# A change to a kernel

A Trainium2 kernel in raw Bass for eight cores. Each change is traced through the code before it is run; then its result is given, and at the end why.

## The inputs

From the reference program:

~~~python
D_MODEL = 2048
BATCH = 1
SEQ = 256
DEPTH = 1
NSA_HEADS = 16
NSA_KV_HEADS = 4
NSA_Q_PER_KV = NSA_HEADS // NSA_KV_HEADS
NSA_HEAD_DIM = 128
CMP_BLOCK = 32
CMP_STRIDE = 16
SLC_BLOCK = 64
SLC_TOP = 16
WINDOW = 512
Q_BLOCK = 128
ROPE_THETA = 500000.0
ROPE_DIM = NSA_HEAD_DIM // 4
SSM_D_INNER = D_MODEL
SSM_HEAD_DIM = 64
SSM_HEADS = SSM_D_INNER // SSM_HEAD_DIM
SSM_GROUPS = 4
SSM_HEADS_PER_GROUP = SSM_HEADS // SSM_GROUPS
SSM_STATE = 128
SSM_CONV = 4
SSM_CHUNK = 128
SSM_CONV_CH = SSM_D_INNER + 2 * SSM_GROUPS * SSM_STATE
PEER_HEADS = 8
PEER_N_KEYS = 128
PEER_N_EXPERTS = PEER_N_KEYS * PEER_N_KEYS
PEER_D_KEY = 256
PEER_TOPK = 16
TOKEN_BLOCK = 128
Q_COLS = NSA_HEADS * NSA_HEAD_DIM
KV_COLS = 3 * 2 * NSA_KV_HEADS * NSA_HEAD_DIM
NSA_GATE_COLS = 3 * NSA_HEADS
Z_COLS = SSM_D_INNER
XBC_COLS = SSM_CONV_CH
DT_COLS = SSM_HEADS
MERGE_COLS = 2 * D_MODEL
IN_SIZES = (Q_COLS, KV_COLS, NSA_GATE_COLS, Z_COLS, XBC_COLS, DT_COLS, MERGE_COLS)
EPS = 1e-6
~~~

The reference program's inputs, by name, type and shape, before any split over the cores:

~~~text
x: float32 [1, 256, 2048]
attn_norm: float32 [1, 2048]
w_in: float32 [1, 2048, 14416]
gate_bias: float32 [1, 2, 2048]
nsa_cmp_pos: float32 [1, 2, 32, 128]
nsa_cmp_w1: float32 [1, 2, 4096, 128]
nsa_cmp_b1: float32 [1, 2, 128]
nsa_cmp_w2: float32 [1, 2, 128, 128]
ssm_conv_w: float32 [1, 4, 3072]
ssm_conv_b: float32 [1, 3072]
ssm_dt_bias: float32 [1, 32]
ssm_a_log: float32 [1, 32]
ssm_d: float32 [1, 32]
ssm_norm: float32 [1, 2048]
w_branch_nsa: float32 [1, 2048, 2048]
w_branch_ssm: float32 [1, 2048, 2048]
w_out: float32 [1, 2048, 2048]
ffn_norm: float32 [1, 2048]
peer_w_q: float32 [1, 2048, 2048]
peer_sub_keys: float32 [1, 8, 2, 128, 128]
peer_u: float32 [1, 16384, 2048]
peer_v: float32 [1, 16384, 2048]
final_norm: float32 [2048]
~~~

## The kernel

This version passes the check below. Parts that the changes do not touch are left out, as marked.

~~~python
from contextlib import ExitStack
import numpy as np
import concourse.bass as bass
from concourse import mybir
from concourse.alu_op_type import AluOpType as ALU
ACT = mybir.ActivationFunctionType
AX = mybir.AxisListType
F32 = mybir.dt.float32
F32R = mybir.dt.float32r
U32 = mybir.dt.uint32
I32 = mybir.dt.int32
P = 128
CORES = 8
D = 2048
KT = D // P
S = 256
ST = S // P
OWN = S // CORES
OWN_AT = S - OWN
J = P // OWN
COLS = D // J
EPS = 1e-6
NEG = -1e30
FLOOR = -3.0e38
HEADS, GROUPS, HD = 16, 4, 128
R = HEADS // GROUPS
SCALE = HD ** -0.5
CB, CS = 32, 16
NC = S // CS - CB // CS + 1
GN = GROUPS * NC
ROPE = HD // 4
THETA = 500000.0
SH, SHG, SPD = 32, 8, 64
CONV = 4
X_T, B_T = 16, 4
PH, NKEY, TOPK = 8, 128, 16
PASSES = PH // J
EXPERTS = PASSES * TOPK
PIECE = 2048
SLOTS = 9
SMALL = SH + 3 * HEADS
AFTER_X = 10
C_IDENT, C_ONES, C_TRI, C_SAME, C_IOTA, C_EYE = 0, P, 2 * P, 3 * P, 4 * P, 4 * P + 16
C_END = C_EYE + OWN
T_MASK, T_CB, T_C01, T_TRI, T_QCOS, T_QSIN = 0, S, S + NC, S + 2 * NC, S + 2 * NC + ST * OWN, \
    S + 2 * NC + ST * OWN + ROPE // 2
T_END = T_QSIN + ROPE // 2
V_AN, V_CW, V_CBI, V_B1, V_POS, V_DTB, V_AL, V_D, V_W2 = 0, 16, 112, 136, 138, 202, 234, 266, 298
V_END = V_W2 + 2 * P
O_SN, O_FFN, O_FIN, O_X = range(4)
def stream_order():
    of = lambda kind, n=KT: [(kind, i) for i in range(n)]
    def spread_over(heavy, light):
        out, taken = [], 0
        for n, piece in enumerate(heavy):
            upto = (n + 1) * len(light) // len(heavy)
            out += [piece] + light[taken:upto]
            taken = upto
        return out
# ... lines 60 to 64 left out
STREAM = stream_order()
AT = {piece: n for n, piece in enumerate(STREAM)}
N_STREAM = len(STREAM)
HEAVY = [piece for piece in STREAM if piece[0] in ("cmpk", "cmpv", "slck", "wink", "v", "b", "x")]
FEATURE = ["cmpk", "cmpv", "slck", "wink", "b", "x"]
OWN_PRODUCTS = ["q", "z", "mg0", "c", "mg1", "bn", "bs", "wo", "wqa", "wqb"]
LAST = {"q": 15, "z": 15, "mg0": 15, "c": 3, "mg1": 15, "bn": 15, "bs": 15, "wo": 15, "wqa": 7, "wqb": 7}
READ_BY = {"q": ("q_raw", 1), "z": ("z_ready", 1), "mg0": ("gate_ready", 1), "c": ("c_kept", 1), "mg1": ("gate_ready", 2),
           "bn": ("bn_gated", 1), "bs": ("bs_gated", 1), "wo": ("x2_ready", 1)}
FIRST_OUT = {"cmpk": 0, "cmpv": 4, "slck": 8, "wink": 12, "v": 16, "b": 20, "x": 24}
K_AT = {"cmpk": 0, "slck": 4, "wink": 8, "cmpv": 12}
def shape_constants():
    r = np.arange(P)
    keep = np.zeros((P, C_END), np.float32)
    keep[:, C_IDENT:C_IDENT + P] = np.eye(P)
    keep[:, C_ONES:C_ONES + P] = 1
    keep[:, C_TRI:C_TRI + P] = r[:, None] <= r[None, :]
    keep[:, C_SAME:C_SAME + P] = r[:, None] % OWN == r[None, :] % OWN
    keep[:, C_IOTA:C_IOTA + 16] = np.arange(16)[None, :]
    t = np.arange(OWN)
    keep[:, C_EYE:C_EYE + OWN] = r[:, None] + (ST - 1) * P == OWN_AT + t[None, :]
    return keep
def core_tables(core):
# ... lines 88 to 97 left out
    for st in range(ST):
        at = r[:, None] + st * P
# ... lines 100 to 103 left out
    key_table = np.concatenate([np.tile(np.cos(ang), (2, 1)), np.concatenate([-np.sin(ang), np.sin(ang)])], axis=1)
    own = ang[:, OWN_AT:].T
    table[:, T_QCOS:T_QCOS + half] = np.tile(np.cos(own), (J, 1))
    table[:, T_QSIN:T_QSIN + half] = np.tile(np.sin(own), (J, 1))
    return table, key_table.astype(np.float32)
class Steps:
    def __init__(self, eng, sem):
        self.eng, self.sem, self.n = eng, sem, 0
    def mark(self, ins):
        self.n += 1
        ins.then_inc(self.sem, 1)
    def wait(self):
        self.eng.wait_ge(self.sem, self.n)
    def __call__(self, ins):
        self.mark(ins)
        self.wait()
    def apart(self, ins):
        self(ins)
        self.eng.nop(nofuse=True)
def build(nc, a):
    with ExitStack() as ctx:
        def sb(name, n, dt=F32, stack=ctx):
            return stack.enter_context(nc.sbuf_tensor(name + "_sb", [P, n], dt))
        def sem(name):
            return ctx.enter_context(nc.semaphore(name))
# ... lines 129 to 144 left out
        q_row, z_row, g0_row, g1_row, sq_row = (sb(n, COLS) for n in ("q_row", "z_row", "g0_row", "g1_row", "sq_row"))
        c_pre = q_row[:, 0:S]
        qT = sb("qT", 512)
        oT = qT
        late_rows = late[:, 0:4 * COLS]
        x2_row, h2_row, fT = (late[:, n * COLS:(n + 1) * COLS] for n in (4, 5, 6))
        kc, vc = sb("kc", GN), sb("vc", GROUPS * HD)
        dtT = conv_buf[:, 0:S]
        hid_row, hid = xs_buf[:, 0:P], xs_buf[:, P:P + 2 * GN]
        const, table, par = sb("const", C_END), sb("table", T_END), sb("par", V_END)
        dt_s = sb("dt_s", 64 * 9)
        key_table, blocks = sb("key_table", 2 * S), sb("blocks", P)
        stat = sb("stat", 160)
        pick = sb("pick", 4 * OWN)
        gate = sb("gate", 64)
        expert = sb("expert", EXPERTS, I32)
        dot, act_row, choice_gate = sb("dot", EXPERTS), sb("act_row", EXPERTS), sb("choice_gate", EXPERTS)
        bank = [ctx.enter_context(nc.psum_tensor(f"bank{i}", [P, 512], F32)) for i in range(8)]
        ident, ones, tri, same = (const[:, c:c + P] for c in (C_IDENT, C_ONES, C_TRI, C_SAME))
        iota16 = const[:, C_IOTA:C_IOTA + 16]
        own_eye = const[:, C_EYE:C_EYE + OWN]
        own_tri = table[:, T_TRI:T_TRI + ST * OWN]
        def own_par(k):
            return late_rows[:, k * COLS:(k + 1) * COLS]
        def slot_ap(n, width=PIECE):
            at = (n % SLOTS) * PIECE
            return ring[:, at:at + width]
        bias_rows = {"mg0": g0_row[0:J, :], "mg1": g1_row[0:J, :]}
# ... lines 173 to 175 left out
        probs = [tok[:, b * 512:(b + 1) * 512] for b in range(2)]
        probs_T = [tok[:, 1024 + b * 512:1024 + (b + 1) * 512] for b in range(2)]
        cmp_probs, cmp_probs_T = tok[:, 2048:2048 + GN], tok[:, 2112:2112 + GROUPS * P]
        def sq_sum(c):
            return mT[:, (4 + c) * S:(5 + c) * S]
        def rot_tmp(n):
            return tok[0:ROPE, (n % 2) * 512:(n % 2 + 1) * 512]
        h_rep = kT[:, 0:D]
        top = kT[:, D:2 * D]
        sub_keys = vtok
        landed = [sem(f"landed{k}") for k in range(SLOTS)]
        gathered = [sem(f"gathered{k}") for k in range(SLOTS)]
        piece_used = sem("piece_used")
        hi_ready, lo_ready = sem("hi_ready"), sem("lo_ready")
        tile_kept = sem("tile_kept")
        v_step, a_step = sem("v_step"), sem("a_step")
        x_in = [sem(f"x_in{c}") for c in range(4)]
        E = {}
        def ev(name):
            if name not in E:
                E[name] = sem(name)
            return E[name]
        block = ctx.enter_context(nc.Block())
        def out_of(kind, i):
            return FIRST_OUT[kind] + i
        def own_no(kind):
            return OWN_PRODUCTS.index(kind)
        def lo_ap(n):
            at = (n % SLOTS) * PIECE
            return ring_lo[:, at:at + PIECE]
        def hi_of(m):
            return w_hi[:, (m % 2) * PIECE:(m % 2 + 1) * PIECE]
        def wait_used(eng, kind, i):
            eng.wait_ge(piece_used, AT[kind, i] + 1)
        def wait_product(eng, kind):
            wait_used(eng, kind, LAST[kind])
        def own_bank(kind):
            return bank[2 + own_no(kind) % 2]
# ... lines 214 to 216 left out
        gathers.append(("v", EXPERTS - 1))
        def gather_no(kind, e):
            return N_STREAM + gathers.index((kind, e))
        def gather_round(n):
            return (n - N_STREAM) // SLOTS + 1
        @block.sync
        def _(sp):
            for c in range(4):
                sp.dma_start(tok[:, c * 1024:(c + 1) * 1024], a["x_T"][:, c * 1024:(c + 1) * 1024]).then_inc(x_in[c], 16)
            for n, (kind, i) in enumerate(STREAM):
                if n >= SLOTS:
                    sp.wait_ge(piece_used, n - SLOTS + 1)
                width = KT * SMALL if kind == "small" else PIECE
                sp.dma_start(slot_ap(n, width), a[kind][i]).then_inc(landed[n % SLOTS], 16)
            sp.wait_ge(ev("out_ready"), 1)
            sp.dma_start(a["out"], h2_row).then_inc(ev("stored"), 16)
            sp.wait_ge(ev("stored"), 16)
        @block.tensor
        def _(pe):
            def use_piece(n):
                pe.wait_ge(landed[n % SLOTS], 16 * (n // SLOTS + 1))
            def wait_bank_read(o):
                if 2 <= o < FIRST_OUT["b"] + 2:
                    pe.wait_ge(tile_kept, o - 1)
                elif o >= 2:
                    pe.wait_ge(ev("conv"), o - 1 - FIRST_OUT["b"])
# ... lines 243 to 274 left out
            def own_h(k):
                return h_end[:, k * 64 + 64 - OWN:(k + 1) * 64]
            def wait_own_bank_read(kind):
                if own_no(kind) >= 2:
                    name, count = READ_BY[OWN_PRODUCTS[own_no(kind) - 2]]
                    pe.wait_ge(ev(name), count)
            def own_piece(n, kind, i, lhs, per=1):
                b, w, cols = own_bank(kind), slot_ap(n), COLS // per
                use_piece(n)
                if i == 0:
                    wait_own_bank_read(kind)
                for k in range(per):
                    kt = i * per + k
                    for j in range(J):
                        at = k * J * cols + j * cols
                        mm = pe.matmul(b[j * OWN:(j + 1) * OWN, 0:cols], lhs(kt), w[:, at:at + cols],
                                       start=(kt == 0), stop=(kt == KT - 1 and kind not in bias_rows))
                mm.then_inc(piece_used, 1)
            def add_bias(kind):
                pe.wait_ge(ev("bias_in"), 48)
                for j in range(J):
                    mm = pe.matmul(own_bank(kind)[j * OWN:(j + 1) * OWN, :], blocks[0:J, j * OWN:(j + 1) * OWN],
                                   bias_rows[kind], start=False, stop=True)
                mm.then_inc(ev("biased"), 1)
            def spread_norms():
                pe.wait_ge(ev("norms_in"), 16)
                pe.wait_ge(ev("conv"), B_T + X_T)
                pe.wait_ge(ev("m_ready"), ST)
                for n in range(3):
                    pe.matmul(bank[(0, 1, 6)[n]][:, :], blocks[0:J, :], norm_rows[:, n * COLS:(n + 1) * COLS], start=True, stop=True)\
                      .then_inc(ev("norm_spread"), 1)
            def from_rows(x):
                return lambda kt: x[:, (kt % J) * P + (kt // J) * OWN:(kt % J) * P + (kt // J + 1) * OWN]
            def turn_rows(x, out, done, n=J):
                for i in range(n):
                    mm = pe.transpose(out[:, i * P:(i + 1) * P], x[:, i * P:(i + 1) * P], ident)
                mm.then_inc(done, 1)
            def c_piece(n, i):
                b, w = own_bank("c"), slot_ap(n)
                use_piece(n)
                if i == 0:
                    wait_own_bank_read("c")
                for k in range(4):
                    kt = i * 4 + k
                    for u in range(2):
                        mm = pe.matmul(b[u * 64:(u + 1) * 64, 0:S], h_end[:, kt * 64:(kt + 1) * 64],
                                       w[:, k * 512 + u * S:k * 512 + (u + 1) * S],
                                       start=(kt == 0), stop=(kt == KT - 1))
                mm.then_inc(piece_used, 1)
# ... lines 324 to 337 left out
            def w1_piece(n, m):
                w = slot_ap(n)
                use_piece(n)
                if m == 0:
                    pe.wait_ge(ev("placed"), 2)
                for l in range(8):
                    at = m * 8 + l
                    for c in range(2):
                        mm = pe.matmul(bank[7][c * 64:c * 64 + GN, 0:P], placed[c][:, at * GN:(at + 1) * GN],
                                       w[:, (l * 2 + c) * P:(l * 2 + c + 1) * P], start=(at == 0), stop=(at == CB - 1))
                mm.then_inc(piece_used, 1)
            def turn_hidden():
                pe.wait_ge(ev("hid_kept"), 2)
                pe.transpose(bank[6][:, 0:P], hid_row[:, :], ident).then_inc(ev("hid_turned"), 1)
            def compress_out():
                pe.wait_ge(ev("hid_ready"), 2)
                w2 = par[:, V_W2:V_W2 + 2 * P]
                pe.matmul(bank[7][:, 0:GN], w2[:, 0:P], hid[:, 0:GN], start=True, stop=True).then_inc(ev("kc_done"), 1)
                for g in range(GROUPS):
                    mm = pe.matmul(bank[6][0:NC, g * P:(g + 1) * P], hid[:, GN + g * NC:GN + (g + 1) * NC],
                                   w2[:, P:2 * P], start=True, stop=True)
                mm.then_inc(ev("vc_done"), 1)
            def q_group(g):
                return qT[:, g * P:(g + 1) * P]
            def cmp_scores():
                pe.wait_ge(ev("q_kept"), 1)
                pe.wait_ge(ev("kc_kept"), 1)
                pe.wait_ge(ev("vc_kept"), 1)
                for g in range(GROUPS):
                    mm = pe.matmul(bank[7][:, g * NC:(g + 1) * NC], q_group(g), kc[:, g * NC:(g + 1) * NC],
                                   start=True, stop=True)
                mm.then_inc(ev("cmp_scores"), 1)
            def scores(g):
                pe.wait_ge(ev("k_roped"), 6)
                if g >= 2:
                    pe.wait_ge(ev("scored"), g - 1)
                for b in range(2):
                    at = (K_AT[("slck", "wink")[b]] + g) * S
                    mm = pe.matmul(bank[4 + g % 2][:, b * S:(b + 1) * S], q_group(g), kT[:, at:at + S],
                                   start=True, stop=True)
                mm.then_inc(ev("scores"), 1)
            def turn_cmp_probs():
                pe.wait_ge(ev("cmp_probs"), 1)
                for g in range(GROUPS):
                    mm = pe.transpose(bank[6][0:NC, g * P:(g + 1) * P], cmp_probs[:, g * NC:(g + 1) * NC], ident)
                mm.then_inc(ev("cmp_turned"), 1)
            def turn_probs(g):
                pe.wait_ge(ev("probs"), g + 1)
                if g == 0:
                    pe.wait_ge(ev("cmp_probs_kept"), 1)
                else:
                    pe.wait_ge(ev("probs_kept"), g)
                turn_rows(probs[g % 2], bank[6], ev("probs_turned"))
            def attend(g):
                pe.wait_ge(ev("probs_kept"), g + 1)
                pe.wait_ge(tile_kept, FIRST_OUT["b"])
                o, pt = bank[7][:, g * P:(g + 1) * P], probs_T[g % 2]
                for b in range(2):
                    for st in range(ST):
                        at = (b * ST + st) * 512 + g * P
                        pe.matmul(o, vtok[:, at:at + P], pt[:, (b * ST + st) * P:(b * ST + st + 1) * P],
                                  start=(b + st == 0), stop=False)
                pe.matmul(o, vc[0:NC, g * P:(g + 1) * P], cmp_probs_T[0:NC, g * P:(g + 1) * P], start=False, stop=True)\
                  .then_inc(ev("attended"), 1)
            def turn_dt():
                pe.wait_ge(ev("dt_kept"), 1)
                for st in range(ST):
                    mm = pe.matmul(bank[4][:, st * SH:(st + 1) * SH], dtT[:, st * P:(st + 1) * P], same[:, 0:SH],
                                   start=True, stop=True)
                mm.then_inc(ev("dt_turned"), 1)
            def decay_sums():
                pe.wait_ge(ev("dta_ready"), 1)
                dta = dt_s[:, 64:128]
                pe.matmul(bank[4][:, 64:96], tri, dta[:, 0:SH], start=True, stop=True)
                pe.matmul(bank[4][:, 96:128], ones, dta[:, 0:SH], start=True, stop=False)
                pe.matmul(bank[4][:, 96:128], tri, dta[:, SH:2 * SH], start=False, stop=True).then_inc(ev("acs_sum"), 1)
            def own_decay_sums():
                pe.wait_ge(ev("own_sums"), 1)
                pe.wait_ge(ev("gates"), 1)
                for half in range(2):
                    mm = pe.matmul(bank[5 + half][:, :], ones, own_sums[:, half * 512:(half + 1) * 512], start=True, stop=True)
                mm.then_inc(ev("own_acs"), 1)
            def turn_c():
                pe.wait_ge(ev("c_kept"), 1)
                pe.wait_ge(ev("scored"), GROUPS)
                for v in range(2):
                    mm = pe.transpose(bank[4][:, v * P:(v + 1) * P], c_pre[:, v * P:(v + 1) * P], ident)
                mm.then_inc(ev("c_turned"), 1)
            def c_times_b():
                pe.wait_ge(ev("b_silu"), B_T)
                pe.wait_ge(ev("c_silu"), 1)
                pe.wait_ge(ev("probs_kept"), GROUPS)
                for st in range(ST):
                    for g in range(GROUPS):
                        mm = pe.matmul(bank[6][:, (st * GROUPS + g) * OWN:(st * GROUPS + g + 1) * OWN],
                                       bT[:, g * S + st * P:g * S + (st + 1) * P], c_T[:, g * OWN:(g + 1) * OWN],
                                       start=True, stop=True)
                mm.then_inc(ev("cb_done"), 1)
            def turn_x(i):
                pe.wait_ge(ev("x_silu"), i + 1)
                if i == 0:
                    pe.wait_ge(ev("c_conv_in"), 1)
                if i >= 2:
                    pe.wait_ge(ev("x_kept"), i - 1)
                for st in range(ST):
                    mm = pe.transpose(bank[4 + i % 2][:, st * P:(st + 1) * P],
                                      xs_buf[:, (i % 2) * S + st * P:(i % 2) * S + (st + 1) * P], ident)
                mm.then_inc(ev("x_turned"), 1)
            def ssm_out():
# ... lines 447 to 457 left out
                mm.then_inc(ev("y_done"), 1)
            def join_rows(x, out, done):
                pe.matmul(out[:, 0:1], same, x, start=True, stop=True).then_inc(done, 1)
            pe.wait_ge(ev("const_in"), 16)
            for c in range(4):
# ... lines 463 to 561 left out
                    pe.wait_ge(ev("sub_keys_in"), 16)
                else:
                    pe.wait_ge(ev("key_scores_kept"), s)
                for c in range(2):
                    for j in range(J):
                        at = ((s * J + j) * 2 + c) * NKEY
                        mm = pe.matmul(bank[5][j * OWN:(j + 1) * OWN, c * NKEY:(c + 1) * NKEY],
                                       qT[:, c * P + j * OWN:c * P + (j + 1) * OWN], sub_keys[:, at:at + NKEY],
                                       start=True, stop=True)
                mm.then_inc(ev("key_scores"), 1)
            pe.wait_ge(ev("h_rep_kept"), J)
            for j in range(J):
                pe.matmul(bank[0][j * OWN:(j + 1) * OWN, :], ident[:, j * OWN:(j + 1) * OWN], x2_row, start=True, stop=False)
            for e in range(EXPERTS):
                n = gather_no("v", e)
                pe.wait_ge(gathered[n % SLOTS], 16 * gather_round(n))
                pe.wait_ge(ev("picked"), e + 1)
                for j in range(J):
                    mm = pe.matmul(bank[0][j * OWN:(j + 1) * OWN, :], pick[:, (e % 4) * OWN:(e % 4 + 1) * OWN],
                                   slot_ap(n)[:, j * COLS:(j + 1) * COLS], start=False, stop=(e == EXPERTS - 1))
                mm.then_inc(ev("v_used"), 1)
            pe.wait_ge(ev("x3_sq"), 1)
            join_rows(stat[:, 0:1], bank[6], ev("x3_sum"))
        @block.gpsimd
        def _(pool):
            pool.wait_ge(ev("sq_ready"), 4)
            pool.dma_start(blocks[0:J, :], a["blocks"]).then_inc(ev("bias_in"), 16)
            for n, kind in enumerate(bias_rows):
                pool.dma_start(bias_rows[kind], a["row_par"][:, n * COLS:(n + 1) * COLS]).then_inc(ev("bias_in"), 16)
            for c in range(4):
                pool.wait_ge(ev("h_ready"), c + 1)
                pool.tensor_copy(h_end[:, c * 256:(c + 1) * 256].rearrange("p (k t) -> p k t", k=4),
                                 tok[:, c * 1024:(c + 1) * 1024].rearrange("p (k t) -> p k t", k=4)[:, :, S - 64:S])\
                    .then_inc(ev("h_end"), 1)
            wait_used(pool, "x", X_T - 1)
            pool.dma_start(norm_rows, a["row_par"][:, 2 * COLS:]).then_inc(ev("norms_in"), 16)
            pool.dma_start(own_par(O_X), a["own_x"]).then_inc(ev("own_x_in"), 16)
            pool.wait_ge(ev("m_ready"), ST)
            pool.dma_start(sub_keys[:, :], a["sub_keys"]).then_inc(ev("sub_keys_in"), 16)
            for m, (kind, e) in enumerate(gathers):
                n = N_STREAM + m
                if kind == "u" and e % TOPK == 0:
                    pool.wait_ge(ev("expert_ready"), e // TOPK + 1)
                if m < SLOTS:
                    pool.wait_ge(piece_used, n - SLOTS + 1)
                else:
                    last_kind, last = gathers[m - SLOTS]
                    pool.wait_ge(ev("u_used" if last_kind == "u" else "v_used"), last + 1)
                pool.indirect_dma_start(slot_ap(n), None, a["peer_" + kind],
                                        bass.IndirectOffsetOnAxis(ap=expert[:, e:e + 1], axis=0))\
                    .then_inc(gathered[n % SLOTS], 16)
        @block.scalar
        def _(act):
            st = Steps(act, a_step)
            act.dma_start(par[:, :], a["par"]).then_inc(ev("par_in"), 16)
            act.dma_start(const[:, :], a["const"]).then_inc(ev("const_in"), 16)
            def copy(out, x):
                return act.activation(out, x, ACT.Copy)
            def root(src, count):
                act.wait_ge(ev(src), count)
                act.activation(stat[:, 2:3], stat[:, 1:2], ACT.Sqrt).then_inc(ev(src + "_root"), 1)
            for c in range(4):
                act.wait_ge(x_in[c], 16)
# ... lines 625 to 630 left out
            def split_hi(m):
                n = AT[HEAVY[m]]
                act.wait_ge(landed[n % SLOTS], 16 * (n // SLOTS + 1))
                if m >= 2:
                    wait_used(act, *HEAVY[m - 2])
                copy(hi_of(m), slot_ap(n)).then_inc(hi_ready, 1)
            split_hi(0)
            for c in range(4):
                act.wait_ge(ev("h_ready"), c + 1)
                copy(h_hi[:, c * 1024:(c + 1) * 1024], tok[:, c * 1024:(c + 1) * 1024]).then_inc(ev("h_hi"), 1)
            def keep_dt():
                wait_used(act, "small", 0)
                copy(dtT[:, :], bank[6][:, 0:S]).then_inc(ev("dt_kept"), 1)
                act.activation(gate[:, 0:12], bank[5][:, 0:12], ACT.Sigmoid).then_inc(ev("gates"), 1)
            def keep_tile(kind, i):
                wait_used(act, kind, i)
                if out_of(kind, i) == 0:
                    act.wait_ge(ev("x_sum"), 1)
                at = (K_AT[kind] + i) * S
                copy(kT[:, at:at + S], bank[out_of(kind, i) % 2][:, 0:S]).then_inc(tile_kept, 1)
            def keep_values(b):
                wait_used(act, "v", 4 * b + 3)
                for t in range(ST):
                    copy(vtok[:, (b * ST + t) * 512:(b * ST + t + 1) * 512], bank[t][:, :]).then_inc(tile_kept, 1)
            def silu_b(g):
                act.wait_ge(ev("conv"), g + 1)
                act.activation(bT[:, g * S:(g + 1) * S], conv_buf[:, (g % 2) * S:(g % 2 + 1) * S], ACT.Silu)\
                   .then_inc(ev("b_silu"), 1)
            def silu_x(i):
                act.wait_ge(ev("conv"), B_T + i + 1)
                if i >= 2:
                    act.wait_ge(ev("x_turned"), i - 1)
                act.activation(xs_buf[:, (i % 2) * S:(i % 2 + 1) * S],
                               conv_buf[:, ((B_T + i) % 2) * S:((B_T + i) % 2 + 1) * S], ACT.Silu)\
                   .then_inc(ev("x_silu"), 1)
            def keep_x(i):
                act.wait_ge(ev("x_turned"), i + 1)
                copy(tok[:, :].rearrange("p (s f) -> p s f", s=ST)[:, :, i * P:(i + 1) * P],
                     bank[4 + i % 2][:, 0:S].rearrange("p (s f) -> p s f", s=ST)).then_inc(ev("x_kept"), 1)
            def exp_scores(g):
                act.wait_ge(ev("scored"), g + 1)
                for b in range(2):
                    part = probs[g % 2][:, b * S:(b + 1) * S]
                    act.activation(part, part, ACT.Exp, bias=stat[:, 16 + g * 2 + b:17 + g * 2 + b],
                                   accum_out=stat[:, 32 + g * 2 + b:33 + g * 2 + b]).then_inc(ev("exps"), 1)
            def keep_probs(g):
                act.wait_ge(ev("probs_turned"), g + 1)
                if g >= 2:
                    act.wait_ge(ev("attended"), g - 1)
                copy(probs_T[g % 2], bank[6][:, :]).then_inc(ev("probs_kept"), 1)
            def gate_of(kind, row, n):
                act.wait_ge(ev("biased"), n)
                act.activation(row, own_bank(kind)[:, :], ACT.Sigmoid).then_inc(ev("gate_ready"), 1)
            def keep_norms():
                for n in range(3):
                    act.wait_ge(ev("norm_spread"), n + 1)
                    copy(own_par(n), bank[(0, 1, 6)[n]][:, :]).then_inc(ev("norm_kept"), 1)
            for n, (kind, i) in enumerate(STREAM[:AT["bs", 0]]):
                if (kind, i) in HEAVY[:-1]:
# ... lines 690 to 737 left out
                elif (kind, i) == ("v", 7):
                    act.wait_ge(ev("cmp_scored"), 1)
                    for g in range(GROUPS):
                        part = cmp_probs[:, g * NC:(g + 1) * NC]
                        act.activation(part, part, ACT.Exp, bias=stat[:, 48 + g:49 + g],
                                       accum_out=stat[:, 56 + g:57 + g]).then_inc(ev("cmp_exps"), 1)
                    exp_scores(0)
                elif (kind, i) == ("b", 0):
# ... lines 746 to 784 left out
            for j in range(J):
                act.wait_ge(ev("h_rep"), j + 1)
                copy(h_rep[:, j * COLS:(j + 1) * COLS], bank[(0, 1, 6, 7)[j]][:, :]).then_inc(ev("h_rep_kept"), 1)
            for s, kind in enumerate(("wqa", "wqb")):
                wait_product(act, kind)
# ... lines 790 to 793 left out
                copy(qT[:, 0:2 * P], bank[4][:, 0:2 * P]).then_inc(ev("pqT_kept"), 1)
                if s == 0:
                    act.wait_ge(ev("choice_in"), 1)
                    act.activation(choice_gate[:, 0:TOPK], choice_gate[:, 0:TOPK], ACT.Exp).then_inc(ev("choice_exp"), 1)
            for e in range(EXPERTS):
                if e == EARLY:
                    act.wait_ge(ev("choice_in"), 2)
                    act.activation(choice_gate[:, TOPK:2 * TOPK], choice_gate[:, TOPK:2 * TOPK], ACT.Exp)\
                       .then_inc(ev("choice_exp"), 1)
                act.wait_ge(ev("u_used"), e + 1)
                act.activation(act_row[:, e:e + 1], dot[:, e:e + 1], ACT.Gelu).then_inc(ev("acted"), 1)
            act.activation(stat[:, 5:6], ones[:, 0:1], ACT.Sqrt)
            act.wait_ge(ev("v_used"), EXPERTS)
            act.activation(sq_row[:, :], bank[0][:, :], ACT.Square, accum_out=stat[:, 0:1]).then_inc(ev("x3_sq"), 1)
            root("x3_var", 1)
        @block.vector
        def _(v):
            st = Steps(v, v_step)
            def inverse_root(var, root, tmp, out):
                st(v.reciprocal(out, root))
                st(v.tensor_tensor(tmp, out, out, ALU.mult))
                st(v.tensor_tensor(tmp, tmp, var, ALU.mult))
                st(v.tensor_scalar(tmp, tmp, -0.5, 1.5, ALU.mult, ALU.add))
                st(v.tensor_tensor(out, out, tmp, ALU.mult))
            def row_rstd(total, n, name):
                v.tensor_scalar(stat[:, 1:2], total, 1.0 / n, EPS, ALU.mult, ALU.add).then_inc(ev(name), 1)
                v.wait_ge(ev(name), 1)
                v.wait_ge(ev(name + "_root"), 1)
                inverse_root(stat[:, 1:2], stat[:, 2:3], stat[:, 3:4], stat[:, 4:5])
# ... lines 823 to 832 left out
            v.wait_ge(ev("x_sum"), 1)
            v.tensor_scalar(mT[:, 0:S], bank[7][:, 0:S], 1.0 / D, EPS, ALU.mult, ALU.add).then_inc(ev("x_var"), 1)
            v.wait_ge(ev("x_var"), 1)
            v.wait_ge(ev("x_root"), 1)
            r1 = mT[:, 3 * S:4 * S]
            inverse_root(mT[:, 0:S], mT[:, S:2 * S], mT[:, 2 * S:3 * S], r1)
            def split_h(c):
                v.wait_ge(ev("h_hi"), c + 1)
                at = slice(c * 1024, (c + 1) * 1024)
                v.tensor_tensor(h_lo[:, at], tok[:, at], h_hi[:, at].bitcast(F32), ALU.subtract).then_inc(ev("h_lo"), 1)
            def split_lo(m):
                n = AT[HEAVY[m]]
                v.wait_ge(hi_ready, m + 1)
                v.tensor_tensor(lo_ap(n), slot_ap(n), hi_of(m).bitcast(F32), ALU.subtract).then_inc(lo_ready, 1)
            for c in range(4):
                x = tok[:, c * 1024:(c + 1) * 1024].rearrange("p (k t) -> p k t", k=4)
# ... lines 849 to 857 left out
            def dt_bias():
                v.wait_ge(ev("dt_turned"), 1)
                st(v.tensor_tensor(by_tile(dt), by_tile(bank[4][:, 0:64]),
                                   par[:, V_DTB:V_DTB + SH].unsqueeze(1).broadcast_to([P, ST, SH]), ALU.add))
                st(v.tensor_scalar(s_, dt, -1.0, None, ALU.mult))
                v.tensor_tensor(mag, dt, s_, ALU.max).then_inc(ev("dt_in"), 1)
# ... lines 864 to 879 left out
            def running_sums():
                v.wait_ge(ev("acs_sum"), 1)
                v.tensor_copy(acs, bank[4][:, 64:128]).then_inc(ev("acs_kept"), 1)
                v.wait_ge(ev("acs_kept"), 1)
                v.wait_ge(ev("k_roped"), 2)
                v.tensor_tensor(heads(own_sums, 0), over_own(acs, ST - 1), own_eye.unsqueeze(1).broadcast_to([P, SH, OWN]),
                                ALU.mult).then_inc(ev("own_sums"), 1)
            def heads(x, t):
                return x[:, t * SH * OWN:(t + 1) * SH * OWN].rearrange("p (h t) -> p h t", h=SH)
            def over_own(x, t):
                return x[:, t * SH:(t + 1) * SH].unsqueeze(2).broadcast_to([P, SH, OWN])
            def segments():
                v.wait_ge(ev("own_acs"), 1)
                for t in range(ST):
# ... lines 894 to 902 left out
                    half = mT[:, t * SH * OWN:(t + 1) * SH * OWN]
                    v.tensor_scalar(half, half, 0.0, None, ALU.min).then_inc(ev("seg_ready"), 1)
            def decay_times_dt():
                for t in range(ST):
                    v.wait_ge(ev("decay"), t + 1)
                    st(v.tensor_tensor(heads(mT, t), heads(mT, t), over_own(dt, t), ALU.mult))
            def rope_k(n):
# ... lines 910 to 925 left out
                st(v.tensor_tensor(two(k), two(k), over(key_table[0:ROPE, 0:S]), ALU.mult))
                v.tensor_tensor(k, k, other, ALU.add).then_inc(ev("k_roped"), 1)
            def place(c):
                src = K_AT[("cmpk", "cmpv")[c]] * S
# ... lines 930 to 935 left out
                for r in range(CB // CS):
                    pos = par[:, V_POS + c * CB + r * CS:V_POS + c * CB + (r + 1) * CS]
                    for g in range(GROUPS):
                        ins = v.tensor_tensor(out[:, r * CS:(r + 1) * CS, g, :], chunks[:, :, g, r:r + NC],
                                              pos.unsqueeze(2).broadcast_to([P, CS, NC]), ALU.add)
                ins.then_inc(ev("placed"), 1)
            def rope_q():
                v.wait_ge(ev("q_raw"), 1)
# ... lines 944 to 952 left out
                st.mark(v.tensor_tensor(x1, tmp[:, 0], tmp[:, 1], ALU.subtract))
                v.tensor_tensor(x2, tmp[:, 2], tmp[:, 3], ALU.add).then_inc(ev("q_roped"), 1)
                st.wait()
            def keep_q():
                v.wait_ge(ev("q_turned"), 1)
                v.tensor_copy(qT[:, :].rearrange("p (g r t) -> p r g t", g=GROUPS, r=R),
                              bank[4][:, :].rearrange("p (r g t) -> p r g t", g=GROUPS, r=R)).then_inc(ev("q_kept"), 1)
            def cmp_score():
                v.wait_ge(ev("cmp_scores"), 1)
                c3 = cmp_probs.rearrange("p (g n) -> p g n", g=GROUPS)
                st(v.scalar_tensor_tensor(c3, bank[7][:, 0:GN].rearrange("p (g n) -> p g n", g=GROUPS), SCALE,
                                          table[:, T_CB:T_CB + NC].unsqueeze(1).broadcast_to([P, GROUPS, NC]),
                                          ALU.mult, ALU.add))
                v.tensor_reduce(stat[:, 48:52], c3, AX.X, ALU.max, negate=True).then_inc(ev("cmp_scored"), 1)
            def cmp_prob():
                v.wait_ge(ev("cmp_exps"), GROUPS)
                v.wait_ge(ev("gates"), 1)
                c3 = cmp_probs.rearrange("p (g n) -> p g n", g=GROUPS)
                st(v.reciprocal(stat[:, 64:68], stat[:, 56:60]))
                st(v.tensor_tensor(stat[:, 64:68], stat[:, 64:68],
                                   gate[:, 0:12].rearrange("p (g b) -> p b g", b=3)[:, 0], ALU.mult))
                st(v.tensor_tensor(c3, c3, table[:, T_C01:T_C01 + NC].unsqueeze(1).broadcast_to([P, GROUPS, NC]), ALU.mult))
                v.tensor_tensor(c3, c3, stat[:, 64:68].unsqueeze(2).broadcast_to([P, GROUPS, NC]), ALU.mult)\
                 .then_inc(ev("cmp_probs"), 1)
            def score(g):
                v.wait_ge(ev("scores"), g + 1)
                if g >= 2:
                    v.wait_ge(ev("probs_turned"), g - 1)
                p3 = probs[g % 2].rearrange("p (b s) -> p b s", b=2)
                st(v.scalar_tensor_tensor(p3, bank[4 + g % 2][:, :].rearrange("p (b s) -> p b s", b=2), SCALE,
                                          table[:, T_MASK:T_MASK + S].unsqueeze(1).broadcast_to([P, 2, S]),
                                          ALU.mult, ALU.add))
                v.tensor_reduce(stat[:, 16 + 2 * g:18 + 2 * g], p3, AX.X, ALU.max, negate=True).then_inc(ev("scored"), 1)
            def prob(g):
                v.wait_ge(ev("exps"), 2 * g + 2)
                w = stat[:, 72 + 2 * g:74 + 2 * g]
                st(v.reciprocal(w, stat[:, 32 + 2 * g:34 + 2 * g]))
                st(v.tensor_tensor(w, w, gate[:, 3 * g + 1:3 * g + 3], ALU.mult))
                p3 = probs[g % 2].rearrange("p (b s) -> p b s", b=2)
                v.tensor_tensor(p3, p3, w.unsqueeze(2).broadcast_to([P, 2, S]), ALU.mult).then_inc(ev("probs"), 1)
            def conv(tile, n, o):
# ... lines 994 to 1001 left out
                for back in range(1, CONV):
                    ins = v.scalar_tensor_tensor(out[:, back:S], u[:, 0:S - back], w(CONV - 1 - back), out[:, back:S],
                                                 ALU.mult, ALU.add)
                    if back < CONV - 1:
                        st(ins)
                ins.then_inc(ev("conv"), 1)
            def conv_c():
                v.wait_ge(ev("c_turned"), 1)
# ... lines 1010 to 1020 left out
            def mixing():
# ... lines 1022 to 1031 left out
                for t in range(ST):
# ... lines 1033 to 1035 left out
                    if t < ST - 1:
                        ins.then_inc(ev("m_ready"), 1)
                    else:
                        st(ins)
                last = mT[:, (ST - 1) * SH * OWN:ST * SH * OWN]
                v.tensor_tensor(last, last, skip, ALU.add).then_inc(ev("m_ready"), 1)
            for n, (kind, i) in enumerate(STREAM[:AT["bs", 0]]):
                if (kind, i) in HEAVY[:-1]:
# ... lines 1044 to 1108 left out
            v.wait_ge(ev("bs_gated"), 1)
            v.tensor_tensor(g1_row[:, :], g1_row[:, :], g0_row[:, :], ALU.add).then_inc(ev("merged"), 1)
            wait_product(v, "wo")
            v.wait_ge(ev("own_x_in"), 16)
            v.tensor_tensor(x2_row, own_bank("wo")[:, :], own_par(O_X), ALU.add).then_inc(ev("x2_ready"), 1)
            v.wait_ge(ev("x2_ready"), 1)
            v.tensor_tensor_reduce(out=sq_row[:, :], in0=x2_row, in1=x2_row, scale=1.0, scalar=0.0,
                                   op0=ALU.mult, op1=ALU.add, accum_out=stat[:, 0:1]).then_inc(ev("x2_sq"), 1)
            v.wait_ge(ev("x2_sum"), 1)
            row_rstd(bank[6][:, 0:1], D, "x2_var")
# ... lines 1119 to 1130 left out
            def choose(s):
# ... lines 1132 to 1162 left out
                both = ((paf, eq, key0), (pbf, eq2, key1))
                for place_, e, _ in both:
                    st.mark(v.tensor_tensor(mat(e), rows(place_), cols(iota16), ALU.is_equal))
                st.wait()
                for c, (_, e, _) in enumerate(both):
                    st.mark(v.tensor_tensor(mat(e), mat(e), cols(sif[:, c * 16:(c + 1) * 16]), ALU.mult))
                st.wait()
                for _, e, key in both:
                    st.mark(v.tensor_reduce(key, mat(e), AX.X, ALU.add))
                st.wait()
                v.scalar_tensor_tensor(expert[:, s * TOPK:(s + 1) * TOPK], key0, float(NKEY), key1, ALU.mult, ALU.add)\
                 .then_inc(ev("expert_ready"), 1)
                g = choice_gate[:, s * TOPK:(s + 1) * TOPK]
                v.tensor_scalar(g, best, best[:, 0:1], None, ALU.subtract).then_inc(ev("choice_in"), 1)
                v.wait_ge(ev("choice_exp"), s + 1)
                st(v.tensor_reduce(total, g, AX.X, ALU.add))
                st(v.reciprocal(total, total))
                st(v.tensor_scalar(g, g, total, None, ALU.mult))
            def u_dot(e):
                n = gather_no("u", e)
                v.wait_ge(gathered[n % SLOTS], 16 * gather_round(n))
                v.tensor_tensor_reduce(out=slot_ap(n), in0=slot_ap(n), in1=h_rep, scale=1.0, scalar=0.0,
                                       op0=ALU.mult, op1=ALU.add, accum_out=dot[:, e:e + 1]).then_inc(ev("u_used"), 1)
            def pick_own(e):
                v.wait_ge(ev("acted"), e + 1)
                if e >= 4:
                    v.wait_ge(ev("v_used"), e - 3)
                v.tensor_scalar(pick[:, (e % 4) * OWN:(e % 4 + 1) * OWN], same[:, 0:OWN], act_row[:, e:e + 1],
                                choice_gate[:, e:e + 1], ALU.mult, ALU.mult).then_inc(ev("picked"), 1)
            choose(0)
            v.wait_ge(ev("h_rep_kept"), J)
            for e in range(EXPERTS):
                if e == EARLY:
                    choose(1)
                u_dot(e)
                if e > 0:
                    pick_own(e - 1)
            pick_own(EXPERTS - 1)
            v.wait_ge(ev("x3_sum"), 1)
            row_rstd(bank[6][:, 0:1], D, "x3_var")
            v.scalar_tensor_tensor(h2_row, bank[0][:, :], stat[:, 4:5], own_par(O_FIN), ALU.mult, ALU.mult)\
             .then_inc(ev("out_ready"), 1)
EARLY = 3
def feature_tiles(w):
    return w.reshape(KT, P, -1, P).transpose(2, 1, 0, 3).reshape(-1, P, KT * P)
def row_tiles(w, per):
    return w.reshape(KT // per, per, P, -1).transpose(0, 2, 1, 3).reshape(KT // per, P, -1)
def own_layout(x):
    return x.reshape(OWN, J, COLS).transpose(1, 0, 2).reshape(P, COLS)
def columns(x):
    return x.reshape(-1, P).T
def spread(x):
    return np.broadcast_to(x, (P, x.shape[-1]))
def lay_out(x, attn_norm, w_in, gate_bias, nsa_cmp_pos, nsa_cmp_w1, nsa_cmp_b1, nsa_cmp_w2, ssm_conv_w, ssm_conv_b,
            ssm_dt_bias, ssm_a_log, ssm_d, ssm_norm, w_branch_nsa, w_branch_ssm, w_out, ffn_norm, peer_w_q,
            peer_sub_keys, peer_u, peer_v, final_norm):
    at = np.cumsum([0, HEADS * HD, 6 * GROUPS * HD, 3 * HEADS, D, (X_T + 2 * B_T) * P, SH, 2 * D])
# ... lines 1220 to 1227 left out
    assert par.shape[1] == V_END
    shared = {
        "small": row_tiles(np.concatenate([dt, gates], axis=1), KT),
        "cmpk": feature_tiles(branch(0, 0)), "cmpv": feature_tiles(branch(0, 1)),
        "slck": feature_tiles(branch(1, 0)), "wink": feature_tiles(branch(2, 0)),
        "v": np.concatenate([row_tiles(branch(b, 1), 4) for b in (1, 2)]),
        "w1": nsa_cmp_w1[0].reshape(2, 4, 8, P, P).transpose(1, 3, 2, 0, 4).reshape(4, P, PIECE),
        "x": feature_tiles(xbc[:, 0:X_T * P]), "b": feature_tiles(xbc[:, X_T * P:(X_T + B_T) * P]),
        "c": row_tiles(xbc[:, (X_T + B_T) * P:], 4),
        "q": row_tiles(q, 1), "z": row_tiles(z, 1), "mg0": row_tiles(merge[:, 0:D], 1), "mg1": row_tiles(merge[:, D:], 1),
        "bn": row_tiles(w_branch_nsa[0], 1), "bs": row_tiles(w_branch_ssm[0], 1), "wo": row_tiles(w_out[0], 1),
        "wqa": row_tiles(peer_w_q[0][:, 0:D // 2], 2), "wqb": row_tiles(peer_w_q[0][:, D // 2:], 2),
        "peer_u": peer_u[0], "peer_v": peer_v[0],
        "sub_keys": peer_sub_keys[0].transpose(3, 0, 1, 2).reshape(P, 2 * PH * NKEY),
        "const": shape_constants(), "par": par,
        "blocks": (np.arange(J)[:, None] == np.arange(P)[None, :] // OWN).astype(np.float32),
        "row_par": np.concatenate([p.reshape(J, COLS) for p in (gate_bias[0, 0], gate_bias[0, 1], ssm_norm[0], ffn_norm[0],
                                                                final_norm)], axis=1),
    }
    shared = {("w_" + n if n in AT_KINDS else n): np.ascontiguousarray(w) for n, w in shared.items()}
    each = []
    for core in range(CORES):
        table, key_table = core_tables(core)
        own = x[0][core * OWN:(core + 1) * OWN]
        seen = np.concatenate([np.zeros((OWN_AT - core * OWN, D), np.float32), x[0][:(core + 1) * OWN]])
# ... lines 1253 to 1256 left out
AT_KINDS = {kind for kind, _ in STREAM}
def kernel(**inputs):
# ... lines 1259 to 1262 left out
    d = {n: nc.dram_tensor(n, x.shape, F32, kind="ExternalInput").ap() for n, x in {**shared, **each[0]}.items()}
# ... lines 1264 to 1266 left out
    a["out"] = nc.dram_tensor("out", (P, COLS), F32, kind="ExternalOutput").ap()
# ... lines 1268 to 1272 left out
~~~

## The check

Each version is built for the chip and then run in the instruction-level simulator with its race detector on. The run must end, and the outputs must be finite and agree with the reference within bounds. A version can fail by a data race, a semaphore race, a deadlock, NaN or inf, wrong values, a read of memory that it has not written, or a refusal by the build. The simulator fills memory that was never written with NaN and refuses most reads of bytes that still belong to an earlier tile. The race detector takes semaphore waits and drains, with what follows from them, as order. Queue order serves between TensorE's matmuls and transposes, except in the row-tile case below; on another engine it does not order a compute instruction's write after an earlier compute instruction's read, whatever the distance. It also counts as data races, when nothing orders them, two engines on one PSUM bank and 32-partition quadrant, reads included; two matmuls from different row tiles of one tiling mode into one bank and quadrant; and two Pool instructions in which different Q7 cores both read or both write the same 16 partitions, the cores being counted from each operand's start partition. A wait on an engine's compute instruction covers its earlier compute instructions. Most reads of SBUF or PSUM bytes last written under another tensor's name are refused, padding included.

## Change 1, to the kernel above

~~~diff
--- before.py
+++ after.py
@@ -39,6 +39,7 @@
 PIECE = 2048
 SLOTS = 9
 SMALL = SH + 3 * HEADS
+QUARTERS, QUARTER = 4, 512
 AFTER_X = 10
 C_IDENT, C_ONES, C_TRI, C_SAME, C_IOTA, C_EYE = 0, P, 2 * P, 3 * P, 4 * P, 4 * P + 16
 C_END = C_EYE + OWN
@@ -157,7 +158,7 @@
         stat = sb("stat", 160)
         pick = sb("pick", 4 * OWN)
         gate = sb("gate", 64)
-        expert = sb("expert", EXPERTS, I32)
+        expert, last_rows = sb("expert", EXPERTS, I32), sb("last_rows", QUARTERS, I32)
         dot, act_row, choice_gate = sb("dot", EXPERTS), sb("act_row", EXPERTS), sb("choice_gate", EXPERTS)
         bank = [ctx.enter_context(nc.psum_tensor(f"bank{i}", [P, 512], F32)) for i in range(8)]
         ident, ones, tri, same = (const[:, c:c + P] for c in (C_IDENT, C_ONES, C_TRI, C_SAME))
@@ -185,6 +186,7 @@
         sub_keys = vtok
         landed = [sem(f"landed{k}") for k in range(SLOTS)]
         gathered = [sem(f"gathered{k}") for k in range(SLOTS)]
+        last_in = [sem(f"last_in{q}") for q in range(QUARTERS)]
         piece_used = sem("piece_used")
         hi_ready, lo_ready = sem("hi_ready"), sem("lo_ready")
         tile_kept = sem("tile_kept")
@@ -571,17 +573,38 @@
                 mm.then_inc(ev("key_scores"), 1)
             pe.wait_ge(ev("h_rep_kept"), J)
             for j in range(J):
-                pe.matmul(bank[0][j * OWN:(j + 1) * OWN, :], ident[:, j * OWN:(j + 1) * OWN], x2_row, start=True, stop=False)
-            for e in range(EXPERTS):
+                for h in range(2):
+                    pe.matmul(bank[h][j * OWN:(j + 1) * OWN, 0:S], ident[:, j * OWN:(j + 1) * OWN],
+                              x2_row[:, h * S:(h + 1) * S], start=True, stop=False)
+            for e in range(EXPERTS - 1):
                 n = gather_no("v", e)
                 pe.wait_ge(gathered[n % SLOTS], 16 * gather_round(n))
                 pe.wait_ge(ev("picked"), e + 1)
+                by_block = slot_ap(n).rearrange("p (h q j c) -> p h j q c", h=2, q=2, j=J)
+                for h in range(2):
+                    for j in range(J):
+                        mm = pe.matmul(bank[h][j * OWN:(j + 1) * OWN, 0:S].rearrange("p (q c) -> p q c", q=2),
+                                       pick[:, (e % 4) * OWN:(e % 4 + 1) * OWN], by_block[:, h, j], start=False, stop=False)
+                mm.then_inc(ev("v_used"), 1)
+            def last_quarter(q):
+                e = EXPERTS - 1
+                pe.wait_ge(last_in[q], 16)
                 for j in range(J):
-                    mm = pe.matmul(bank[0][j * OWN:(j + 1) * OWN, :], pick[:, (e % 4) * OWN:(e % 4 + 1) * OWN],
-                                   slot_ap(n)[:, j * COLS:(j + 1) * COLS], start=False, stop=(e == EXPERTS - 1))
-                mm.then_inc(ev("v_used"), 1)
-            pe.wait_ge(ev("x3_sq"), 1)
-            join_rows(stat[:, 0:1], bank[6], ev("x3_sum"))
+                    at = q * QUARTER + j * P
+                    mm = pe.matmul(bank[q // 2][j * OWN:(j + 1) * OWN, (q % 2) * P:(q % 2 + 1) * P],
+                                   pick[:, (e % 4) * OWN:(e % 4 + 1) * OWN], slot_ap(gather_no("v", e))[:, at:at + P],
+                                   start=False, stop=(q % 2 == 1))
+                mm.then_inc(ev("quarter_done"), 1)
+            def join_half(h):
+                pe.wait_ge(ev("x3_sq"), h + 1)
+                mm = pe.matmul(bank[6][:, 0:1], same, stat[:, 80 + h:81 + h], start=(h == 0), stop=(h == 1))
+                if h == 1:
+                    mm.then_inc(ev("x3_sum"), 1)
+            pe.wait_ge(ev("picked"), EXPERTS)
+            for q in range(QUARTERS):
+                last_quarter(q)
+            join_half(0)
+            join_half(1)
         @block.gpsimd
         def _(pool):
             pool.wait_ge(ev("sq_ready"), 4)
@@ -607,9 +630,17 @@
                 else:
                     last_kind, last = gathers[m - SLOTS]
                     pool.wait_ge(ev("u_used" if last_kind == "u" else "v_used"), last + 1)
-                pool.indirect_dma_start(slot_ap(n), None, a["peer_" + kind],
-                                        bass.IndirectOffsetOnAxis(ap=expert[:, e:e + 1], axis=0))\
-                    .then_inc(gathered[n % SLOTS], 16)
+                if (kind, e) == ("v", EXPERTS - 1):
+                    pool.wait_ge(ev("last_rows_ready"), 1)
+                    for q in range(QUARTERS):
+                        pool.indirect_dma_start(slot_ap(n)[:, q * QUARTER:(q + 1) * QUARTER], None,
+                                                a["peer_v"].rearrange("e (q c) -> (e q) c", q=QUARTERS),
+                                                bass.IndirectOffsetOnAxis(ap=last_rows[:, q:q + 1], axis=0))\
+                            .then_inc(last_in[q], 16)
+                else:
+                    pool.indirect_dma_start(slot_ap(n), None, a["peer_" + kind],
+                                            bass.IndirectOffsetOnAxis(ap=expert[:, e:e + 1], axis=0))\
+                        .then_inc(gathered[n % SLOTS], 16)
         @block.scalar
         def _(act):
             st = Steps(act, a_step)
@@ -803,8 +834,10 @@
                 act.wait_ge(ev("u_used"), e + 1)
                 act.activation(act_row[:, e:e + 1], dot[:, e:e + 1], ACT.Gelu).then_inc(ev("acted"), 1)
             act.activation(stat[:, 5:6], ones[:, 0:1], ACT.Sqrt)
-            act.wait_ge(ev("v_used"), EXPERTS)
-            act.activation(sq_row[:, :], bank[0][:, :], ACT.Square, accum_out=stat[:, 0:1]).then_inc(ev("x3_sq"), 1)
+            for h in range(2):
+                act.wait_ge(ev("quarter_done"), 2 * h + 2)
+                act.activation(sq_row[:, h * S:(h + 1) * S], bank[h][:, 0:S], ACT.Square,
+                               accum_out=stat[:, 80 + h:81 + h]).then_inc(ev("x3_sq"), 1)
             root("x3_var", 1)
         @block.vector
         def _(v):
@@ -1172,6 +1205,12 @@
                 st.wait()
                 v.scalar_tensor_tensor(expert[:, s * TOPK:(s + 1) * TOPK], key0, float(NKEY), key1, ALU.mult, ALU.add)\
                  .then_inc(ev("expert_ready"), 1)
+                if s == PASSES - 1:
+                    st(v.scalar_tensor_tensor(total, key0[:, TOPK - 1:TOPK], float(NKEY), key1[:, TOPK - 1:TOPK],
+                                              ALU.mult, ALU.add))
+                    for q in range(QUARTERS):
+                        ins = v.tensor_scalar(last_rows[:, q:q + 1], total, float(QUARTERS), float(q), ALU.mult, ALU.add)
+                    ins.then_inc(ev("last_rows_ready"), 1)
                 g = choice_gate[:, s * TOPK:(s + 1) * TOPK]
                 v.tensor_scalar(g, best, best[:, 0:1], None, ALU.subtract).then_inc(ev("choice_in"), 1)
                 v.wait_ge(ev("choice_exp"), s + 1)
@@ -1198,10 +1237,19 @@
                 if e > 0:
                     pick_own(e - 1)
             pick_own(EXPERTS - 1)
+            for h in range(2):
+                v.wait_ge(ev("x3_sq"), h + 1)
+                st.mark(v.tensor_tensor(x2_row[:, h * S:(h + 1) * S], bank[h][:, 0:S], own_par(O_FIN)[:, h * S:(h + 1) * S],
+                                        ALU.mult))
             v.wait_ge(ev("x3_sum"), 1)
-            row_rstd(bank[6][:, 0:1], D, "x3_var")
-            v.scalar_tensor_tensor(h2_row, bank[0][:, :], stat[:, 4:5], own_par(O_FIN), ALU.mult, ALU.mult)\
-             .then_inc(ev("out_ready"), 1)
+            v.tensor_scalar(stat[:, 1:2], bank[6][:, 0:1], 1.0 / D, EPS, ALU.mult, ALU.add).then_inc(ev("x3_var"), 1)
+            v.wait_ge(ev("x3_var"), 1)
+            v.wait_ge(ev("x3_var_root"), 1)
+            var, y, tmp = stat[:, 1:2], stat[:, 4:5], stat[:, 3:4]
+            st(v.reciprocal(y, stat[:, 2:3]))
+            st(v.scalar_tensor_tensor(tmp, y, var, y, ALU.mult, ALU.mult))
+            st(v.tensor_scalar(tmp, tmp, -0.5, 1.5, ALU.mult, ALU.add))
+            v.tensor_scalar(h2_row, x2_row, y, tmp, ALU.mult, ALU.mult).then_inc(ev("out_ready"), 1)
 EARLY = 3
 def feature_tiles(w):
     return w.reshape(KT, P, -1, P).transpose(2, 1, 0, 3).reshape(-1, P, KT * P)
@@ -1237,7 +1285,8 @@
         "q": row_tiles(q, 1), "z": row_tiles(z, 1), "mg0": row_tiles(merge[:, 0:D], 1), "mg1": row_tiles(merge[:, D:], 1),
         "bn": row_tiles(w_branch_nsa[0], 1), "bs": row_tiles(w_branch_ssm[0], 1), "wo": row_tiles(w_out[0], 1),
         "wqa": row_tiles(peer_w_q[0][:, 0:D // 2], 2), "wqb": row_tiles(peer_w_q[0][:, D // 2:], 2),
-        "peer_u": peer_u[0], "peer_v": peer_v[0],
+        "peer_u": peer_u[0],
+        "peer_v": peer_v[0].reshape(-1, J, QUARTERS, P).transpose(0, 2, 1, 3).reshape(-1, D),
         "sub_keys": peer_sub_keys[0].transpose(3, 0, 1, 2).reshape(P, 2 * PH * NKEY),
         "const": shape_constants(), "par": par,
         "blocks": (np.arange(J)[:, None] == np.arange(P)[None, :] // OWN).astype(np.float32),
~~~

### Trace

1. Diff, in order.
- `QUARTERS, QUARTER = 4, 512`.
- `last_rows`, [128, 4] I32, joins SBUF: 16 bytes per partition.
- Four semaphores `last_in`.
- PE: the final accumulation moves from `bank[0]` (512 columns) to columns 0:256 of `bank[0]` and `bank[1]`. Experts 0..30 use a 3-D view, expert 31 goes by quarters with `quarter_done`, and `join_half` sums two partial columns into `bank[6]`.
- Pool: the last gather becomes four, indexed by `last_rows`.
- ACT: two half Squares into `stat` columns 80 and 81.
- DVE: `choose(1)` makes `last_rows`; the tail multiplies by `own_par(O_FIN)` into `x2_row` first, then applies a shorter root step.
- Host: `peer_v` columns are permuted.

2. Constants: OWN = 256/8 = 32, J = 4, COLS = 512, PASSES = 2, EXPERTS = 32. There are 64 gathers, and `("v", 31)` is the last, m = 63.

3. Does the host permutation match the PE view? `reshape(-1, J, QUARTERS, P).transpose(0, 2, 1, 3)` sends original column j*512 + Q*128 + c to Q*512 + j*128 + c. The view `"p (h q j c) -> p h j q c"` reads (2h+q)*512 + j*128 + c for output column q*128 + c of bank h, block j. Original column inside block j is therefore h*256 + q*128 + c, which is what `x2_row[:, h * S:(h + 1) * S]` seeds. For h=1, j=2, q=1, c=5: position 3*512+256+5 = 1797, from original 2*512+3*128+5, column 389 of block 2; bank 1 column 133, and 256+133 = 389. They agree. `peer_u` is not permuted, and `h_rep` is unchanged.

4. Does the quarter form land alike? For q=3, j=2: `at` = 1536+256 = 1792, output `bank[1]`, columns 128:256, partitions 64:96. This is the same place as in step 3.

5. Are the accumulation flags right with two banks? Each bank × quadrant gets exactly one `start=True`, at the seed, over columns 0:256; all later matmuls have `start=False`. The Trainium skill's PSUM page says that a first-matmul flag clears the whole bank on the written quadrants; no second one comes in banks 0 or 1. By that page, `stop` has no observable effect on hardware. Contraction covers all 128 rows, so no two row tiles share a bank.

6. Is `bank[1]` free at the seed? ACT copied `bank[(0, 1, 6, 7)[j]]` into `h_rep`, and PE first does `pe.wait_ge(ev("h_rep_kept"), J)`. All four reads are done. The printed code after that uses banks 4 and 5 before this point only.

7. Who counted on the 32nd `v_used`? The loop now gives 31. `pick_own(31)` waits for 28. Pool's wait at m uses the gather nine before, so at m = 63 it is gather 54, whose v index is at most 30. ACT's old wait for 32 is replaced. Nothing printed still needs 32.

8. `last_in`: each q gets one DMA, +16, and PE waits for 16 on its own semaphore. Intermediate values cannot serve. The slot itself is protected by the unchanged wait on gather m-9; quarters occupy disjoint columns, 0:512 up to 1536:2048. `pick` slot 31%4 = 3 is covered by `pe.wait_ge(ev("picked"), EXPERTS)`.

9. Indices: `total` = 128*key0 + key1 for column 15, under 16384; `last_rows` = 4*total + q, at most 65535, exact in fp32. The view `"e (q c) -> (e q) c"` has rows of 512 elements, steps 2048 and 512 merging into 65536 rows. Row 4e+q holds quarter q of expert e. The first expert gives rows 0..3, the last 65532..65535; in bounds.

10. Is `total` raced? It is written through `st`, so the four readers follow its completion. A later `st(v.tensor_reduce(total, g, ...))` overwrites it with no direct wait on those reads. Between them stands `choice_in`, incremented by a DVE instruction after the readers; ACT waits `choice_in` 2, then increments `choice_exp`; DVE waits `choice_exp` 2. A wait on an engine's compute instruction covers its earlier compute instructions, so the reads are ordered. The definition of `total` lies in left-out lines; whether it shares bytes with `best` is not shown.

11. Pool waits `last_rows_ready` 1, attached to the fourth write, which covers the first three. That increment occurs in `choose(1)` without depending on the last gather, so no cycle arises. PE waits on gathers issued in order by Pool, whose slot waits name earlier uses.

12. Banks at the tail. ACT waits `quarter_done` 2, then reads bank 0 while PE writes bank 1 for q = 2, 3. DVE reads bank 0 only after `x3_sq` 1, when ACT may be in bank 1. At `quarter_done` 4 ACT reads bank 1; DVE follows after `x3_sq` 2. PE then writes only `bank[6]`. No two engines meet in a bank.

13. `join_half(0)` starts and `join_half(1)` accumulates on `bank[6]`, column 0; each waits for its `x3_sq` count, so `stat` 80 and 81 are written by ACT first. Earlier printed columns end at 79 (72+2*3+1). Earlier DVE uses of 80 and 81, if any unseen, precede ACT through `picked` and `quarter_done`. `x3_sum` comes from the second join alone, and DVE reads after it.

14. Is overwriting `x2_row` safe? Its PE readers are the seed matmuls, before `quarter_done`; its DVE readers precede `picked`, which reaches DVE again through PE, ACT and `x3_sq`. The halves are separate. `own_par(O_FIN)` is late block 2, `x2_row` block 4, `h2_row` block 5: no overlap.

15. Arithmetic: y = 1/root; `scalar_tensor_tensor(tmp, y, var, y, mult, mult)` is y*var*y; tmp becomes 1.5 - 0.5*var*y². The final product `x2_row * y * tmp` equals x3 * final norm * refined rstd. Order: `x3_var` is waited by DVE and by ACT's `root`, and `"x3_var_root"` is the name it increments. Every `st` wait includes the two marked products, so `x2_row`, `y` and `tmp` are complete before the last instruction. Its two pointer scalars are both fp32, and each operation takes at most one PSUM tensor.

16. The riskiest new accesses are the row-split indirect gather, closed by `last_rows_ready`, `last_in[q]` and the merged view, and the early reuse of `total`, closed by the `choice_in`/`choice_exp` round trip. The left-out definition of `total` and the builder's scaling of the index on a rearranged view leave a small doubt. The forecast is that the version passes.

Verdict before the run: it passes the check (chance of passing: 83 in 100).

### Result

The version passed the check. It also gave the right result on a Trainium2 chip.

## Why change 1 passed

A near version failed with a data race:

~~~text
PsumBankConflict: PSUM bank conflict (core 0): DVE READ(bank0) and the earlier PE WRITE(bank0) both use PSUM bank 0, partitions 0-31, and nothing orders them: the earlier instruction is PE instruction #3032 and engine DVE is only synchronized with PE instructions through #3031.
Prior Instruction I-3892 :  PE Matmult wait:S[last_in1]>=16 out=[dt.float32@bank0_set+128:[[512, 32], [1, 128]]] in=[dt.float32@ring_sb_set+2560:[[18432, 128], [1, 128]], dt.float32@pick_sb_set+96:[[128, 128], [1, 32]]] start_tensor_calc=False stop_tensor_calc=True tile_size=(128, 32) tile_position=(0, 0) 
[cut]
~~~

From that version to this one:

~~~diff
--- before.py
+++ after.py
@@ -574,13 +574,16 @@
             pe.wait_ge(ev("h_rep_kept"), J)
             for j in range(J):
-                pe.matmul(bank[0][j * OWN:(j + 1) * OWN, :], ident[:, j * OWN:(j + 1) * OWN], x2_row, start=True, stop=False)
+                for h in range(2):
+                    pe.matmul(bank[h][j * OWN:(j + 1) * OWN, 0:S], ident[:, j * OWN:(j + 1) * OWN],
+                              x2_row[:, h * S:(h + 1) * S], start=True, stop=False)
             for e in range(EXPERTS - 1):
                 n = gather_no("v", e)
                 pe.wait_ge(gathered[n % SLOTS], 16 * gather_round(n))
                 pe.wait_ge(ev("picked"), e + 1)
-                by_block = slot_ap(n).rearrange("p (q j c) -> p j q c", q=QUARTERS, j=J)
-                for j in range(J):
-                    mm = pe.matmul(bank[0][j * OWN:(j + 1) * OWN, :].rearrange("p (q c) -> p q c", q=QUARTERS),
-                                   pick[:, (e % 4) * OWN:(e % 4 + 1) * OWN], by_block[:, j], start=False, stop=False)
+                by_block = slot_ap(n).rearrange("p (h q j c) -> p h j q c", h=2, q=2, j=J)
+                for h in range(2):
+                    for j in range(J):
+                        mm = pe.matmul(bank[h][j * OWN:(j + 1) * OWN, 0:S].rearrange("p (q c) -> p q c", q=2),
+                                       pick[:, (e % 4) * OWN:(e % 4 + 1) * OWN], by_block[:, h, j], start=False, stop=False)
                 mm.then_inc(ev("v_used"), 1)
             def last_quarter(q):
@@ -589,19 +592,18 @@
                 for j in range(J):
                     at = q * QUARTER + j * P
-                    mm = pe.matmul(bank[0][j * OWN:(j + 1) * OWN, q * P:(q + 1) * P],
+                    mm = pe.matmul(bank[q // 2][j * OWN:(j + 1) * OWN, (q % 2) * P:(q % 2 + 1) * P],
                                    pick[:, (e % 4) * OWN:(e % 4 + 1) * OWN], slot_ap(gather_no("v", e))[:, at:at + P],
-                                   start=False, stop=True)
+                                   start=False, stop=(q % 2 == 1))
                 mm.then_inc(ev("quarter_done"), 1)
-            def join_quarter(q):
-                pe.wait_ge(ev("x3_sq"), q + 1)
-                mm = pe.matmul(bank[6][:, 0:1], same, stat[:, 80 + q:81 + q], start=(q == 0), stop=(q == QUARTERS - 1))
-                if q == QUARTERS - 1:
+            def join_half(h):
+                pe.wait_ge(ev("x3_sq"), h + 1)
+                mm = pe.matmul(bank[6][:, 0:1], same, stat[:, 80 + h:81 + h], start=(h == 0), stop=(h == 1))
+                if h == 1:
                     mm.then_inc(ev("x3_sum"), 1)
             pe.wait_ge(ev("picked"), EXPERTS)
             for q in range(QUARTERS):
                 last_quarter(q)
-                if q > 0:
-                    join_quarter(q - 1)
-            join_quarter(QUARTERS - 1)
+            join_half(0)
+            join_half(1)
         @block.gpsimd
         def _(pool):
@@ -833,8 +835,8 @@
                 act.activation(act_row[:, e:e + 1], dot[:, e:e + 1], ACT.Gelu).then_inc(ev("acted"), 1)
             act.activation(stat[:, 5:6], ones[:, 0:1], ACT.Sqrt)
-            for q in range(QUARTERS):
-                act.wait_ge(ev("quarter_done"), q + 1)
-                act.activation(sq_row[:, q * P:(q + 1) * P], bank[0][:, q * P:(q + 1) * P], ACT.Square,
-                               accum_out=stat[:, 80 + q:81 + q]).then_inc(ev("x3_sq"), 1)
+            for h in range(2):
+                act.wait_ge(ev("quarter_done"), 2 * h + 2)
+                act.activation(sq_row[:, h * S:(h + 1) * S], bank[h][:, 0:S], ACT.Square,
+                               accum_out=stat[:, 80 + h:81 + h]).then_inc(ev("x3_sq"), 1)
             root("x3_var", 1)
         @block.vector
@@ -1236,8 +1238,8 @@
                     pick_own(e - 1)
             pick_own(EXPERTS - 1)
-            for q in range(QUARTERS):
-                v.wait_ge(ev("quarter_done"), q + 1)
-                cols_q = slice(q * P, (q + 1) * P)
-                st.mark(v.tensor_tensor(x2_row[:, cols_q], bank[0][:, cols_q], own_par(O_FIN)[:, cols_q], ALU.mult))
+            for h in range(2):
+                v.wait_ge(ev("x3_sq"), h + 1)
+                st.mark(v.tensor_tensor(x2_row[:, h * S:(h + 1) * S], bank[h][:, 0:S], own_par(O_FIN)[:, h * S:(h + 1) * S],
+                                        ALU.mult))
             v.wait_ge(ev("x3_sum"), 1)
             v.tensor_scalar(stat[:, 1:2], bank[6][:, 0:1], 1.0 / D, EPS, ALU.mult, ALU.add).then_inc(ev("x3_var"), 1)
~~~

The version could most easily have broken at the last accumulation, where PE is still writing later quarters while ACT and DVE begin to read. Three engines then work on the same 32-partition quadrants, so only separate banks, or an order between the accesses, can keep them apart. Here `bank[q // 2]` puts quarters 0 and 1 in `bank[0]` and quarters 2 and 3 in `bank[1]`. ACT reads `bank[h]` only after `act.wait_ge(ev("quarter_done"), 2 * h + 2)`, when PE has finished that bank. DVE reads it only after `v.wait_ge(ev("x3_sq"), h + 1)`, when ACT has finished it too.

The near version kept all four quarters in `bank[0]`, and both readers waited on `v.wait_ge(ev("quarter_done"), q + 1)` or its ACT twin. The message names a DVE read of bank 0 against PE instruction #3032, the `last_in1` matmul at bank offset 128, partitions 0-31, with DVE synchronized only through #3031. That is DVE reading quarter 0 while PE starts quarter 1. The rule is the check's, in agreement with the Trainium skill's PSUM page: two engines conflict by bank and quadrant, not by address. Its ACT and DVE reads of one quarter also had no order between them; the message does not name that pair.

The trace in hindsight. The forecast was right. Step 12 decided it: it orders PE, ACT and DVE by bank through `quarter_done` and `x3_sq`. Its "PE then writes only `bank[6]`" agrees with `join_half`. Step 14's "DVE readers precede `picked`" holds for the printed readers.

Step 15 is right that "each operation takes at most one PSUM tensor", and its "Every `st` wait includes the two marked products" holds because `mark` raises `n` to include them, which the step does not quote.

Step 10 left the definition of `total` open, in left-out lines, and step 16 doubted the index scaling on the rearranged view; the pass and the right chip result settle both for this run. Step 6 rested on printed code only.

To carry over. When a change lets ACT and DVE read part of an accumulation while TensorE still writes the rest, check that the unfinished part lies in another PSUM bank or another 32-partition quadrant, and that the two readers are themselves ordered on each bank and quadrant they share; disjoint columns do not separate them.
